# A change to a kernel

A Trainium2 kernel in Tile. Each change is traced through the code before it is run; then its result is given, and at the end why.

## The inputs

From the reference program:

~~~python
D_MODEL = 1024
BATCH = 1
SEQ = 1024
DEPTH = 1
DEC_BATCH = 1
DEC_SEQ = 32
PAST_LEN = 512
CHUNK = 64
Q_BLOCK = 128
EPS = 1e-6
GLA_HEADS = 4
GLA_DK = D_MODEL // 2 // GLA_HEADS
GLA_DV = D_MODEL // GLA_HEADS
GLA_KEY = GLA_HEADS * GLA_DK
GLA_VAL = GLA_HEADS * GLA_DV
GLA_RANK = 16
GLA_TAU = 16.0
DIFF_HEADS = 8
DIFF_HD = D_MODEL // (2 * DIFF_HEADS)
DIFF_VD = 2 * DIFF_HD
DIFF_QK = DIFF_HEADS * 2 * DIFF_HD
DIFF_VAL = DIFF_HEADS * DIFF_VD
ROT_DIM = DIFF_HD // 4
ROPE_THETA = 500000.0
IN_SIZES = (GLA_KEY, GLA_KEY, GLA_VAL, GLA_RANK, GLA_VAL,
            DIFF_QK, DIFF_QK, DIFF_VAL, DIFF_VAL,
            D_MODEL, D_MODEL)
IN_TOTAL = sum(IN_SIZES)
IN_SPLITS = tuple(int(s) for s in np.cumsum(IN_SIZES)[:-1])
kernel_name = 'hybrid_gla_diffattn_stream_step'
F32 = jnp.float32
_drawn_inputs = setup_inputs
def setup_inputs(seed: int = 0) -> dict:
    key = jax.random.key(seed)
    ks = jax.random.split(key, 20)
    n = jax.random.normal
    return {
        'x_prompt': n(ks[0], (BATCH, SEQ, D_MODEL), F32),
        'x_sample': n(ks[1], (DEC_BATCH, DEC_SEQ, D_MODEL), F32),
        'cache_diff_k': n(ks[2], (DEPTH, DEC_BATCH, PAST_LEN, DIFF_HEADS, DIFF_VD), F32),
        'cache_diff_v': n(ks[3], (DEPTH, DEC_BATCH, PAST_LEN, DIFF_HEADS, DIFF_VD), F32),
        'state_gla': n(ks[4], (DEPTH, DEC_BATCH, GLA_HEADS, GLA_DK, GLA_DV), F32),
        'pre_norm_g': 1.0 + 0.05 * n(ks[5], (DEPTH, D_MODEL), F32),
        'w_in': n(ks[6], (DEPTH, D_MODEL, IN_TOTAL), F32) * D_MODEL ** -0.5,
        'gla_w_a2': n(ks[7], (DEPTH, GLA_RANK, GLA_KEY), F32) * GLA_RANK ** -0.5,
        'gla_b_a': 0.1 * n(ks[8], (DEPTH, GLA_KEY), F32),
        'gla_norm_g': 1.0 + 0.05 * n(ks[9], (DEPTH, GLA_DV), F32),
        'diff_lambda_q1': 0.1 * n(ks[10], (DEPTH, DIFF_HD), F32),
        'diff_lambda_k1': 0.1 * n(ks[11], (DEPTH, DIFF_HD), F32),
        'diff_lambda_q2': 0.1 * n(ks[12], (DEPTH, DIFF_HD), F32),
        'diff_lambda_k2': 0.1 * n(ks[13], (DEPTH, DIFF_HD), F32),
        'diff_subln_g': 1.0 + 0.05 * n(ks[14], (DEPTH, DIFF_VD), F32),
        'w_proj_gla': n(ks[15], (DEPTH, GLA_VAL, D_MODEL), F32) * GLA_VAL ** -0.5,
        'w_proj_diff': n(ks[16], (DEPTH, DIFF_VAL, D_MODEL), F32) * DIFF_VAL ** -0.5,
        'w_out': n(ks[17], (DEPTH, D_MODEL, D_MODEL), F32) * D_MODEL ** -0.5,
        'post_norm_g': 1.0 + 0.05 * n(ks[18], (DEPTH, D_MODEL), F32),
    }
def setup_inputs(seed=0):
    import zlib
    import numpy as np
    out = dict(_drawn_inputs(seed))
    spreads = {}
    factors = {}
    for name, (base, spread) in spreads.items():
        noise = np.random.default_rng([zlib.crc32(name.encode()), seed]).standard_normal(out[name].shape)
        drawn = base * np.exp(spread * noise) if base else spread * noise
        out[name] = __import__('jax').numpy.asarray(drawn.astype(out[name].dtype))
    for name, factor in factors.items():
        out[name] = (out[name] * factor).astype(out[name].dtype)
    return out
~~~

## The kernel

This version passes the check below. Parts that the changes do not touch are left out, as marked.

~~~python
import math
from contextlib import ExitStack, nullcontext
import numpy as np
import concourse.bass as bass
import concourse.tile as tile
from concourse import mybir
from concourse._compat import with_exitstack
from concourse.masks import make_identity
F32 = mybir.dt.float32
F32R = mybir.dt.float32r
I32 = mybir.dt.int32
AF = mybir.ActivationFunctionType
# ... lines 13 to 16 left out
P = 128
NP = 1024
NS = 32
T = NP + NS
D = 1024
KT = D // P
PAST = 512
GH, GDV = 4, 256
DH, HD = 8, 64
NQ = NP // P
EPS = 1e-6
WC = 352
CHUNKS = [(c * WC, WC) for c in range(T // WC)]
TAU = 16.0
GATE_LIM = 60.0
LAM_INIT = 0.8 - 0.6 * math.exp(0.0)
LEVELS = [64, 32, 16, 8, 4, 2, 1]
# ... lines 34 to 48 stand in the diff
        self.t = 0.0
        self.at = {}
        self.banks = {k: [0.0] * n for k, n in banks.items()}
        self.held = []
    def mark(self, event):
        self.at[event] = self.t
    def free(self, tag, latency):
        self.held.remove(tag)
        self.banks[tag].append(self.t + latency)
    def divide(self, banks):
        assert not self.held
        self.banks = {k: [self.t] * n for k, n in banks.items()}
    def _ready(self, step):
        _, needs, banks = step
        r = max([self.at.get(e, math.inf) + lat for e, lat in needs], default=0.0)
# ... lines 64 to 68 left out
    def run(self, heads, until=lambda: False):
# ... lines 70 to 72 left out
        while not until():
# ... lines 74 to 77 left out
            pick = next((i for i, r in enumerate(ready) if r <= self.t), None)
# ... lines 79 to 82 left out
            cost, _, banks = heads[pick][1]
# ... lines 84 to 93 left out
def hybrid_step_kernel(ctx: ExitStack, tc: tile.TileContext, a):
    nc = tc.nc
    mm = nc.tensor.matmul
    act = nc.scalar.activation
    ve = nc.vector
    dma = nc.sync.dma_start
    st = nc.sync.dma_start
    def pool(name, bufs=1, **kw):
        return tc.alloc_tile_pool(name=name, bufs=bufs, **kw)
    dram = ctx.enter_context(tc.tile_pool(name="dram", bufs=1, space=DRAM))
    cst = ctx.enter_context(tc.tile_pool(name="cst", bufs=1))
# ... lines 105 to 118 left out
    def dbank(name):
        return bank_of("s", name)
    def tbank(name):
        return bank_of("t", name)
    def obank(name):
        return bank_of("o", name)
    divide(BANKS)
    ident = cst.tile([P, P], F32, name="ident")
    make_identity(nc, ident)
    eps = cst.tile([P, 1], F32, name="eps")
    ve.memset(eps, EPS)
    mhalf = cst.tile([P, 4], F32, name="mhalf")
    nc.gpsimd.memset(mhalf, -0.5)
    def rsqrt_mean(s, w, n, cnt):
        ve.tensor_scalar(s[0:w, 0:n], s[0:w, 0:n], 1.0 / cnt, EPS, op0=ALU.mult, op1=ALU.add)
# ... lines 134 to 143 stand in the diff
    ygd = dram.tile([KT, P, T], F32, name="ygd")
    ydd = dram.tile([KT, P, T], F32, name="ydd")
    thd = dram.tile([2, KT, P, T], F32, name="thd")
    ptd = dram.tile([KT, P, T], F32, name="ptd")
    msd = dram.tile([DH, NP], F32, name="msd")
    rsd = dram.tile([DH, NP], F32, name="rsd")
    def x_pair(name):
        return [xp.tile([P, n, 2, T], F32R, tag=f"x{n}", name=f"{name}{n}") for n in (6, 2)]
    X = x_pair("X")
    xs = [X[k // 6][:, k % 6] for k in range(KT)]
    wp = pool("wp", bufs=2)
    v1 = pool("v1")
    ssx = v1.tile([P, NQ + 1], F32, name="ssx")
    xrs = {}
    def norm_square(i):
        t0 = i * P
        w = P if i < NQ else NS
        xn = v1.tile([P, D], F32, tag="xn", bufs=2, name="xn")
        dma(xn[0:w], a["xn"][t0 : t0 + w, :])
        xr = v1.tile([P, KT, P], F32, tag="xr", bufs=2, name="xr")
        dma(xr[:, :, 0:w], a["xT"][i] if i < NQ else a["xTs"])
        if i == 0:
            dma(vecs, a["vecs"])
        s = ssx[0:w, i : i + 1]
        act(xn[0:w], xn[0:w], AF.Square, accum_out=s)
        rsqrt_mean(ssx[:, i : i + 1], w, 1, D)
        xrs[i] = xr
    def norm_scale(i):
        w = P if i < NQ else NS
        ps = tbank("ps_n")
        mm(ps[:, 0:w], ssx[0:w, i : i + 1].to_broadcast([w, P]), ident[0:w, 0:w], start=True, stop=True)
        return xrs[i], ps, i * P, w
    def norm_apply(xr, ps, t0, w, g):
        lo, n = (0, 6) if g == 0 else (6, 2)
        for k in range(lo, lo + n):
            ve.scalar_tensor_tensor(xr[:, k, 0:w], xr[:, k, 0:w], g_pre[:, k : k + 1], ps[:, 0:w],
                                    op0=ALU.mult, op1=ALU.mult)
        act(X[g][:, :, 0, t0 : t0 + w], xr[:, lo : lo + n, 0:w], AF.Copy)
    def norm_low(xr, ps, t0, w, g):
        lo, n = (0, 6) if g == 0 else (6, 2)
        ve.tensor_tensor(X[g][:, :, 1, t0 : t0 + w], xr[:, lo : lo + n, 0:w], X[g][:, :, 0, t0 : t0 + w].bitcast(F32),
                         op=ALU.subtract)
    def norm_tile(i):
        s = norm_scale(i)
        for step in (norm_apply, norm_low):
# ... lines 189 to 195 stand in the diff
    def sample_mm(ps, pair, wh, wl):
        mm(ps[0:64], pair[:, 0, :], wh[:, 0, :], start=True, stop=False)
        for k in range(KT):
# ... lines 199 to 206 stand in the diff
    def sample_tiled(ps, x, w):
        for k in range(KT):
            r = k % 4 * NS
            mm(ps[r : r + NS], x[:, k, :], w[:, k, :], start=k < 4, stop=k >= 4, tile_position=(0, r))
    def sample_sum(dst, ps):
        act(dst, ps[32:64], AF.Copy)
        for r in (0, 64, 96):
            ve.tensor_tensor(dst, ps[r : r + NS], dst, op=ALU.add)
    wrs = {}
    def value_weights(u):
        wr = wrs[u] = v1.tile([P, KT, 512], F32, tag="wr", name="wr")
        wh = v1.tile([P, KT, 512], F32R, tag="wh", bufs=2, name="wh")
        wl = v1.tile([P, KT, 512], F32R, tag="wl", bufs=2, name="wl")
        for k in range(0, KT, 2):
            k2 = slice(k, k + 2)
            dma(wr[:, k2], a["wv"][u, :, k2])
            yield wh, wl
            act(wh[:, k2], wr[:, k2], AF.Copy)
            yield wh, wl
            ve.tensor_tensor(wl[:, k2], wr[:, k2], wh[:, k2].bitcast(F32), op=ALU.subtract)
            yield wh, wl
    def value_tile(u, i, ps):
        t0 = i * P
        dst = (gvd if u < 2 else a["newv"])[:, (u % 2) * 512 : (u % 2) * 512 + 512]
        vo = v1.tile([P, 512], F32, tag="vo", bufs=2, name="vo")
        if i < NQ:
            act(vo, ps, AF.Copy)
            st(dst[t0 : t0 + P, :], vo)
        else:
            if u:
                sample_sum(vo[0:32], ps)
            else:
                act(vo[0:32], ps[32:64], AF.Copy)
                ve.tensor_tensor(vo[0:32], ps[0:32], vo[0:32], op=ALU.add)
            st(dst[NP:T, :], vo[0:32])
    def value_mm(i, wh, wl, meanwhile=lambda: None):
        ps = bank("ps_v")
# ... lines 244 to 290 left out
    with tc.manual_schedule(engines={E.PE, E.Activation, E.DVE, E.Pool}):
# ... lines 292 to 314 left out
        ps = bank("ps_v")
        def first(p, ks):
            for k in ks:
                mm(ps, xs[k][:, p == 1, 0:P], wv[p == 2][:, k, :], start=(p == k == 0), stop=(p == 2 and k == KT - 1))
        first(0, range(6))
        first(1, range(6))
# ... lines 321 to 324 left out
        for p, ks in ((0, (6, 7)), (1, (6, 7)), (2, range(8))):
            first(p, ks)
# ... lines 327 to 330 left out
        nxt = weights(1)
        for i in range(1, NQ + 1):
            value_tile(0, i - 1, ps)
            if i == NQ:
                xsm = sample_pair(xs, "xsm")
            def meanwhile():
                norm_tile(i + 1)
                if i < NQ - 1:
                    norm_square(i + 2)
                if i in (3, 4, 5, 6):
# ... lines 341 to 355 stand in the diff
        le = cst.tile([P, 2], F32, name="le")
        act(le, ls, AF.Exp)
        neglam = cst.tile([P, 1], F32, name="neglam")
        ve.tensor_tensor(neglam, le[:, 1:2], le[:, 0:1], op=ALU.subtract)
        ve.tensor_scalar(neglam, neglam, LAM_INIT, None, op0=ALU.subtract)
        coef = cst.tile([P, 1], F32, name="coef")
        ve.memset(coef, 1.0)
        for r in (32, 96):
            ve.tensor_copy(coef[r : r + 32], neglam[r : r + 32])
        wv = nxt
    for u in range(1, 4):
        ps = bank("ps_v")
        sample_tiled(ps, xsw, wrs[u])
        value_tile(u, NQ, ps)
        nxt = list(value_weights(u + 1))[-1] if u < 3 else None
        for i in range(NQ):
# ... lines 372 to 375 left out
    v1.release()
    tp = pool("tp", side="right", reuse_waits="tile")
    divide(BANKS_GLA)
    S = Order({tag: n for tag, (n, _) in BANKS_GLA.items()})
    def odd(pl, k, n, **kw):
        return pl.tile([P, k * n + 32], F32R, **kw)[:, 16 : 16 + k * n].rearrange("p (k n) -> p k n", k=k)
    def wtile(b):
        wr = wp.tile([P, KT, P], F32, tag="wr", bufs=1, name="wr")
        dma(wr, a["w128"][b])
        wh = odd(wp, KT, P, tag="wh", name="wh")
        act(wh, wr, AF.Copy)
        wl = odd(wp, KT, P, tag="wl", name="wl")
        nc.gpsimd.tensor_tensor(wl, wr, wh.bitcast(F32), op=ALU.subtract)
        return wh, wl
    def proj(w, src, evac):
        wh, wl = w
        for t0, n in CHUNKS:
            ps = bank("ps_w")
            for k in range(KT):
                mm(ps[:, :n], wh[:, k, :], src[k][:, 0, t0 : t0 + n], start=(k == 0), stop=False)
                mm(ps[:, :n], wl[:, k, :], src[k][:, 0, t0 : t0 + n], start=False, stop=False)
                mm(ps[:, :n], wh[:, k, :], src[k][:, 1, t0 : t0 + n], start=False, stop=(k == KT - 1))
            evac(ps[:, :n], slice(t0, t0 + n))
    def fill(jobs, src):
        w = wtile(jobs[0][0])
        for ji, (b, event, begin, needs) in enumerate(jobs):
            wh, wl = w
            evac = done = None
            for t0, n in CHUNKS:
                ps = None
                for k in range(KT):
                    if k % N["fill"] == 0:
                        yield 0.45 * N["fill"], (needs if ps is None else []), (["pj"] if ps is None else [])
                        if evac is None:
                            if ji + 1 < len(jobs):
                                w = wtile(jobs[ji + 1][0])
                            evac, done = begin()
                        if ps is None:
                            ps = bank("ps_w")
                    mm(ps[:, :n], wh[:, k, :], src[k][:, 0, t0 : t0 + n], start=(k == 0), stop=False)
                    mm(ps[:, :n], wl[:, k, :], src[k][:, 0, t0 : t0 + n], start=False, stop=False)
                    mm(ps[:, :n], wh[:, k, :], src[k][:, 1, t0 : t0 + n], start=False, stop=(k == KT - 1))
                with tc.high_priority(offset=N["evac"]):
                    evac(ps[:, :n], slice(t0, t0 + n))
                S.free("pj", W["w_pj"])
            done()
            S.mark(event)
    def silu_into(dst):
        def evac(ps, sl):
            act(dst[:, sl], ps, AF.Tanh, scale=0.5)
            ve.scalar_tensor_tensor(dst[:, sl], dst[:, sl], 1.0, ps, op0=ALU.add, op1=ALU.mult)
        return evac
    def gate_job(b, w, j):
        def begin():
            th = rp.tile([P, T], F32, tag="gate", name="gate")
            return (lambda ps, sl: act(th[:, sl], ps, AF.Tanh, scale=0.5)), (lambda: st(thd[w, j], th))
        return b, ("gate", w, j), begin, []
# ... lines 433 to 438 stand in the diff
            store[h] = gp.tile([P, T], F32, tag=name, name=name)
            return (lambda ps, sl: act(store[h][:, sl], ps, AF.Copy, scale=scale)), (lambda: None)
        return b, (name, h), begin, needs
    def gla_silu_job(h, e):
        def begin():
            gsg[h, e] = tp.tile([P, T], F32, tag=f"sg{e}", name="sg")
            return silu_into(gsg[h, e]), (lambda: None)
        return BLK_GG + 2 * h + e, ("sg", h, e), begin, [(("gla", h - 1), 0.0)] if h else []
    def gla_prep(h):
        b = tp.tile([P, T], F32, tag="b", name="b")
        t1 = gp.tile([P, T], F32, tag="t1", name="t1")
        t2 = gp.tile([P, T], F32, tag="t2", name="t2")
        for t0, n in CHUNKS:
            yield 0.15, [], ["s"]
            sl = slice(t0, t0 + n)
            ps = dbank("ps_z")
# ... lines 455 to 457 left out
            S.free("s", W["z_s"])
        S.mark(("z", h))
        act(t1, t1, AF.Exp, scale=-1.0)
        act(t1, t1, AF.Ln, bias=1.0)
        ve.tensor_tensor(t2, t2, t1, op=ALU.subtract)
        for c0 in range(0, T, P):
            n = min(P, T - c0)
            ve.tensor_tensor_scan(b[:, c0 : c0 + n], ones[:, :n], t2[:, c0 : c0 + n], 0.0, op0=ALU.mult, op1=ALU.add)
        fm = gp.tile([P, 1], F32, tag="fm", name="fm")
        ve.tensor_reduce(fm, b, axis=AX.X, op=ALU.min)
        yield 0.1, [(("z", h), W["z"])], ["t"]
        pf = tbank("pf")
        nc.tensor.transpose(pf[0:1, 0:P], fm, ident)
        f1 = gp.tile([1, 1], F32, tag="f1", name="f1")
        ve.tensor_reduce(f1, pf[0:1, 0:P], axis=AX.X, op=ALU.min)
        fl = gp.tile([1, 1], I32, tag="fl", name="fl")
        ve.tensor_scalar(fl, f1, -TAU * GATE_LIM, None, op0=ALU.is_lt)
        S.free("t", W["pf_t"])
        act(t1, b, AF.Exp, scale=1.0 / TAU)
        ve.tensor_scalar(t2, b, -TAU * GATE_LIM, None, op0=ALU.max)
        act(t2, t2, AF.Exp, scale=-1.0 / TAU)
        yield 0.05, [(("q", h), W["gq"]), (("k", h), W["gk"])], []
        q, k = gq[h], gk[h]
        qh = gp.tile([P, T], F32R, tag="qh", bufs=2, name="qh")
        ql = gp.tile([P, T], F32R, tag="ql", bufs=2, name="ql")
        kh = gp.tile([P, T], F32R, tag="kh", name="kh")
        kl = gp.tile([P, T], F32R, tag="kl", name="kl")
        ve.tensor_tensor(t1, q, t1, op=ALU.mult)
        act(qh, t1, AF.Copy)
        ve.tensor_tensor(ql, t1, qh.bitcast(F32), op=ALU.subtract)
        ve.tensor_tensor(t2, k, t2, op=ALU.mult)
        act(kh, t2, AF.Copy)
        ve.tensor_tensor(kl, t2, kh.bitcast(F32), op=ALU.subtract)
# ... lines 491 to 506 left out
        ps = tbank("ps_as")
# ... lines 508 to 514 left out
    def gla_exact(h):
        q, k, b, qh, ql, ar, fl = gst8[h]
        en = mybir.EngineType
        pv = nc.gpsimd
        flag = nc.values_load(fl[0:1, 0:1], engines=[en.PE, en.Activation, en.Pool, en.SP], min_val=0, max_val=1)
        with tc.If(flag > 0):
            for li, half in enumerate(LEVELS + [0]):
                mask = gp.tile([P, P], F32, tag="sm", name="mask")
                dma(mask, a["masks"][li])
                if half:
# ... lines 525 to 530 left out
                    for dst, i0, i1, src in ((e1, bv, ref, q), (e2, ref, bv, k)):
                        dv = dst[:, :ncol].rearrange("p (c s) -> p c s", s=blk)
# ... lines 533 to 553 left out
    def gla_head(h):
        q, k, b, qh, ql, ar, fl = gst8[h]
        ah = gp.tile([P, 9, P], F32R, tag="ah", name="ah")
        al = gp.tile([P, 9, P], F32R, tag="al", name="al")
# ... lines 558 to 567 left out
        act(b, b, AF.Exp, scale=1.0 / TAU)
        ve.tensor_tensor(k, k, b, op=ALU.mult)
# ... lines 570 to 572 left out
        for c0, n, w in ((8, 1, NS), (0, 4, P), (4, 4, P)):
# ... lines 574 to 577 left out
            pv = ps[0:w, 0 : n * P].rearrange("p (c s) -> p c s", s=P)
# ... lines 579 to 583 left out
        def load_v(pr):
            n, w = (2, P) if pr < 4 else (1, NS)
            vr = tp.tile([P, 2, GDV], F32, tag="vr", name="vr")
            vh = gp.tile([P, 2, GDV], F32R, tag="vh", bufs=2, name="vh")
            vl = gp.tile([P, 2, GDV], F32R, tag="vl", bufs=2, name="vl")
            dma(vr[0:w, 0:n, :], gvd[pr * 2 * P : pr * 2 * P + n * w, h * GDV : (h + 1) * GDV]
                .rearrange("(c p) e -> p c e", p=w))
            act(vh[0:w, 0:n], vr[0:w, 0:n], AF.Copy)
            nc.gpsimd.tensor_tensor(vl[0:w, 0:n], vr[0:w, 0:n], vh[0:w, 0:n].bitcast(F32), op=ALU.subtract)
            S.mark(("v", h, pr))
            vq[pr] = vh, vl
        load_v(4)
        for grp in (2, 0, 1):
# ... lines 597 to 610 left out
            for c in cs:
# ... lines 612 to 616 left out
                vh, vl = vq[c // 2]
                vh, vl = vh[0:w, c % 2, :], vl[0:w, c % 2, :]
# ... lines 619 to 638 left out
                po = obank("po")
# ... lines 640 to 655 left out
            for e in range(2):
# ... lines 657 to 665 left out
                st(ygd[h * 2 + e, :, tsl], yt[:, : n * w])
        S.mark(("gla", h))
    gates = [(BLK_MB + j, 1, j) for j in range(KT)] + [(BLK_MA + j, 0, j) for j in range(KT)]
    first = lambda: tc.high_priority(offset=N["first"])
    PE = {mybir.EngineType.PE}
    def prep_thread():
        for h in range(GH):
            if h:
                yield 0.0, [(("kd", h - 1), 0.0)], []
            yield from gla_prep(h)
            yield 0.4, [(("a", h), W["a"])], []
            gla_exact(h)
            S.mark(("if", h))
    def gla_thread():
        for h in range(GH):
            yield 0.0, [(("if", h), 0.0)], []
            yield from gla_head(h)
    jobs = []
    for h in range(GH + 1):
        if h:
            jobs += [gla_silu_job(h - 1, 0), gla_silu_job(h - 1, 1)]
        if h < GH:
            jobs += [gla_job(BLK_GQ + h, h, gq, "q", float(P ** -0.5), [(("if", h - 1), 0.0)] if h else []),
                     gla_job(BLK_GK + h, h, gk, "k", 1.0, [(("kt", h - 1, 4), 0.0)] if h else [])]
        jobs += [gate_job(*gates.pop(0)) for _ in range(GATES_GLA[h])]
    with tc.manual_schedule(engines=PE):
        left = S.run([[gla_thread(), None, first], [prep_thread(), None, nullcontext],
                      [fill(jobs, xs), None, nullcontext]],
                     until=lambda: ("on", GH - 1, 1) in S.at and jobs[-1][1] in S.at)
    gp.release()
    divide(BANKS)
    S.divide({tag: n for tag, (n, _) in BANKS.items()})
    dp = pool("dp", reuse_waits="tile")
    ct = dp.tile([P, T], F32, name="ct")
    dma(ct, a["ropec"])
    stb = dp.tile([P, T], F32, name="stb")
# ... lines 702 to 710 stand in the diff
    smp = tp.tile([P, 32, NS], F32, tag="b", name="smp")
    pT = smp[:, 0:10, :].rearrange("p (c h) t -> p c h t", h=2)
    vsm = smp[:, 10:18, :].rearrange("p (h a) t -> p h (a t)", h=2)
    ys = smp[:, 18:20, :].rearrange("p a t -> p (a t)")
    def sam(n, h):
        return smp[:, 20 + 4 * n + h % 4, :]
    dqs, dks, dsg = {}, {}, {}
    def parts(n, cnt):
        return [slice(i * n // cnt, (i + 1) * n // cnt) for i in range(cnt)]
    SC = HD ** -0.5
    def rot_job(b, event, needs, split):
        def begin():
            r = dp.tile([P, T], F32, tag="rr", name="rr")
            def done():
                for m in range(2):
                    o = m * HD
                    dma(sw[o : o + 8], r[o + 8 : o + 16])
                    dma(sw[o + 8 : o + 16], r[o : o + 8])
                nc.gpsimd.tensor_tensor(sw, sw, stb, op=ALU.mult)
                for c in parts(T, N["rr"]):
                    ve.tensor_tensor(r[:, c], r[:, c], ct[:, c], op=ALU.mult)
                for c in parts(T, N["rr"]):
                    ve.tensor_tensor(r[:, c], r[:, c], sw[:, c], op=ALU.add)
# ... lines 734 to 814 stand in the diff
        ve.scalar_tensor_tensor(pt[0][:, 0:w], pt[0][:, 0:w], sm[:, 0:1], pt[1][:, 0:w], op0=ALU.mult, op1=ALU.add)
# ... lines 816 to 822 stand in the diff
            att = {}
            yield 0.0, [(("dq", h), 0.0), (("dk", h), 0.0)], []
            yield from diff_scores(h, 0, att)
            if fin is not None:
                yield from fin
            vr = tp.tile([P, NQ, P], F32, tag="sg1", name="vr")
            dma(vr, a["newv"][0:NP, h * P : h * P + P].rearrange("(c p) e -> p c e", p=P))
            vh = odd(dp, NQ, P, tag="vh", name="vh")
            vl = odd(dp, NQ, P, tag="vl", name="vl")
            act(vh, vr, AF.Copy)
            nc.gpsimd.tensor_tensor(vl, vr, vh.bitcast(F32), op=ALU.subtract)
            S.mark(("dv", h))
            osb = tp.tile([P, NP], F32, tag="o", name="osb")
            sqo = rp.tile([P, NP], F32, tag="gst", name="sqo")
            for i in range(NQ):
                g = i // 2
                if i + 1 < NQ:
                    yield from diff_scores(h, i + 1, att)
                p, lat = att.pop(i)
                if i % 2 == 0:
                    ah = dp.tile([P, NQ, 256], F32R, tag="ah", name="ah")
                    al = dp.tile([P, NQ, 256], F32R, tag="al", name="al")
                dsl = slice((i % 2) * P, (i % 2) * P + P)
                for j0 in range(0, i + 1, 4):
                    nj = min(4, i + 1 - j0)
                    yield 0.11 * nj, [(("p", h, i), lat)], ["t"]
                    ps = tbank("ps_t")
                    for j in range(j0, j0 + nj):
                        nc.tensor.transpose(ps[:, (j - j0) * P : (j - j0 + 1) * P], p[:, j * P : j * P + P], ident)
                    pv = ps[:, : nj * P].rearrange("p (c s) -> p c s", s=P)
                    act(ah[:, j0 : j0 + nj, dsl], pv, AF.Copy)
                    ve.tensor_tensor(al[:, j0 : j0 + nj, dsl], pv, ah[:, j0 : j0 + nj, dsl].bitcast(F32),
                                     op=ALU.subtract)
                    S.free("t", W["tr_t"])
# ... lines 857 to 874 stand in the diff
        def ctile(h, shape, name):
            return (tp, rp)[h % 2].tile(shape, F32, tag=("vr", "a2s")[h % 2], name=name)
        def load_k(h):
            kc = ctile(h, [P, PAST], "kc")
            dma(kc, a["cachek"][h])
            S.mark(("kc", h))
            return kc
        def load_v(h):
            vcs = ctile(h, [P, 4, P], "vcs")
            dma(vcs, a["cachev"][:, h * P : h * P + P].rearrange("(c p) e -> p c e", p=P))
            dma(vsm[0:NS, h % 2], a["newv"][NP:T, h * P : h * P + P])
            S.mark(("sv", h))
            return vcs
# ... lines 888 to 908 stand in the diff
            sm = tp.tile([P, 1], F32, tag="sm", name="sm")
            act(p, ps[:, 0:w], AF.Exp, bias=nm, accum_out=sm)
            S.free("s", W["ss_s"])
            r1 = tp.tile([P, 1], F32, tag="r1", name="r1")
            ve.reciprocal(r1, sm)
            ve.tensor_tensor(r1, r1, coef, op=ALU.mult)
            ve.tensor_scalar(p, p, r1, None, op0=ALU.mult)
            S.mark(("sp", h0))
            for c0, n, kw in ((0, 4, P), (4, 1, NS)):
                yield 0.11 * n, [(("sp", h0), W["sp"])], ["t"]
                pt = tbank("ps_st")
                for c in range(c0, c0 + n):
                    nc.tensor.transpose(pt[0:kw, (c - c0) * P : (c - c0 + 1) * P], p[:, c * P : c * P + kw], ident)
                pv = pt[0:kw, 0 : n * P].rearrange("p (c h m t) -> p c h m t", h=2, m=2, t=NS)
                act(pT[0:kw, c0 : c0 + n], pv[:, :, :, 0, :], AF.Copy)
                ve.tensor_tensor(pT[0:kw, c0 : c0 + n], pv[:, :, :, 1, :], pT[0:kw, c0 : c0 + n], op=ALU.add)
# ... lines 925 to 939 stand in the diff
            ve.tensor_scalar(os_, os_, ss, None, op0=ALU.mult)
            S.mark(("so", h0))
            yield 0.1, [(("so", h0), W["so"])], ["t"]
            pt = tbank("ps_so")
            nc.tensor.transpose(pt[:, 0:64], os_, ident[0:64, 0:64])
            for h in hs:
                y = ys[:, (h - h0) * NS : (h - h0 + 1) * NS]
                ve.scalar_tensor_tensor(y, pt[:, (h - h0) * NS : (h - h0 + 1) * NS], gs_half, sgs[h],
                                        op0=ALU.mult, op1=ALU.mult)
                st(ydd[h, :, NP:T], y)
            S.free("t", W["so_t"])
    jobs = []
    for h in range(-1, DH):
        need = [(("qk", h - 1), 0.0)] if h >= 1 else []
        n = GATES_DIFF[h + 1]
        if h + 1 < DH:
            jobs.append(rot_job(BLK_DQ + h + 1, ("dq", h + 1), need, split_q(h + 1)))
# ... lines 957 to 964 stand in the diff
                             [fill(jobs, xs), None, nullcontext]],
                     until=lambda: ("pv", DH - 1, 3) in S.at and jobs[-1][1] in S.at)
    dp.release()
    yp = pool("yp", reuse_waits="tile")
    ytiles = [yp.tile([P, 2, T], F32R, tag=f"y{k}", name=f"y{k}") for k in range(KT)]
    lp_ = pool("ldp", reuse_waits="tile")
    def ld(name):
        return lp_.tile([P, T], F32, tag="ld", bufs=3, name=name)
    def load_split(src, dst, stage, scale=lambda k, r: None):
        for k in range(KT):
            r = stage(k)
            dma(r, src[k])
            scale(k, r)
            y = dst[k]
            act(y[:, 0, :], r, AF.Copy)
            ve.tensor_tensor(y[:, 1, :], r, y[:, 0, :].bitcast(F32), op=ALU.subtract)
    load_split(ygd, ytiles, lambda k: ld("ygr"))
    tha = {}
    def load_tha(j):
        if j < KT:
            tha[j] = ld("tha")
            dma(tha[j], thd[0, j])
    def pg_evac(j):
        def evac(ps, sl):
            ve.scalar_tensor_tensor(tha[j][:, sl], tha[j][:, sl], 1.0, ps, op0=ALU.add, op1=ALU.mult)
        return evac
    def pg_first():
# ... lines 992 to 995 left out
        for j, k in sorted(((j, k) for j in range(2) for k in range(KT)), key=lambda e: (e[1] + N["lead"] * e[0], e[0])):
            yield 1.36, [(("qk", DH - 1), W["yg0"] + W["yg"] * k)], [] if b else ["pj", "pj", "s", "s"]
            if not b:
                d = [dbank("ps_w") for _ in range(2)]
# ... lines 1000 to 1014 left out
        yield from fill([pg_job(j) for j in range(2, KT)], ytiles)
    def pg_job(j):
        def begin():
            def done():
                st(ptd[j], tha[j])
                load_tha(j + 2)
            return pg_evac(j), done
        return BLK_PG + j, ("pg", j), begin, []
    with tc.manual_schedule(engines=PE):
        S.run(left + [[pg_first(), None, nullcontext]])
    tp.release()
# ... lines 1026 to 1028 left out
    dma(gpost, a["gpost"].to_broadcast([P, D]))
# ... lines 1030 to 1032 left out
    dma(rs, msd)
    act(rs, rs, AF.Ln, bias=eps[0:DH])
    act(rs, rs, AF.Exp, scale=-0.5)
    st(rsd, rs)
    rsb = {}
    def scale(k, r):
        if k % 2 == 0:
            rsb[0] = cp.tile([P, 2, NP], F32, tag="cwh", name="rsb")
            dma(rsb[0], rsd[k : k + 2, :].unsqueeze(0).to_broadcast([P, 2, NP]))
        ve.tensor_tensor(r[:, 0:NP], r[:, 0:NP], rsb[0][:, k % 2], op=ALU.mult)
    load_split(ydd, yd, lambda k: cp.tile([P, T], F32, tag=("cwr", "cwl")[k % 2], name="ydr"), scale)
    mg = []
    for j in range(KT):
        th = ld("thb")
        dma(th, thd[1, j])
        pt = ld("ptl")
        dma(pt, ptd[j])
        y = yp.tile([P, 2, T], F32R, tag=f"y{j}", name=f"m{j}")
        def evac(ps, sl, th=th, pt=pt, y=y):
            ve.scalar_tensor_tensor(th[:, sl], th[:, sl], 1.0, ps, op0=ALU.add, op1=ALU.mult)
            ve.tensor_tensor(pt[:, sl], pt[:, sl], th[:, sl], op=ALU.add)
            act(y[:, 0, sl], pt[:, sl], AF.Copy, scale=0.5)
# ... lines 1055 to 1061 stand in the diff
        wr = cp.tile([P, KT, 256], F32, tag="cwr", name="cwr")
        dma(wr, a["wout"][u])
        if u == 0:
            wh = cp.tile([P, KT, 256], F32R, tag="cwh", name="cwh")
            wl = cp.tile([P, KT, 256], F32R, tag="cwl", name="cwl")
        else:
            wh, wl = (C[:, n, 16 : 16 + KT * 256].rearrange("p (k n) -> p k n", k=KT) for n in (2 * u - 2, 2 * u - 1))
        for k in range(0, KT, 2):
            k2 = slice(k, k + 2)
            act(wh[:, k2], wr[:, k2], AF.Copy)
            ve.tensor_tensor(wl[:, k2], wr[:, k2], wh[:, k2].bitcast(F32), op=ALU.subtract)
# ... lines 1073 to 1078 stand in the diff
    ogw = [wp.tile([P, D], F32, tag=t, name=f"ogw{t}{n}") for t in ("wh", "wl") for n in range(2)]
    og += ogw
    ssq = op.tile([P, 9, 4], F32, name="ssq")
    for u in range(4):
        wh, wl = cw[u]
        csl = slice(u * 256, u * 256 + 256)
        raw = cp.tile([P, KT, 256], F32, tag="cwr", name="raw")
        dma(raw, a["wout"][u])
        for i in range(NQ + 1):
            t0 = i * P
            w = P if i < NQ else NS
            ps = (bank, dbank)[i % 2]("ps_c")[:, 0:256]
            if i < NQ:
                for k in range(KT):
                    mm(ps, mg[k][:, 0, t0 : t0 + P], wh[:, k, :], start=(k == 0), stop=False)
                    mm(ps, mg[k][:, 1, t0 : t0 + P], wh[:, k, :], start=False, stop=False)
                    mm(ps, mg[k][:, 0, t0 : t0 + P], wl[:, k, :], start=False, stop=(k == KT - 1))
                src = ps
            else:
                sample_tiled(ps, mgs, raw)
                tl = op.tile([NS, 256], F32, tag="tl", name="tl")
                sample_sum(tl, ps)
                src = tl
            sqj = op.tile([P, 256], F32, tag="sqj", name="sqj")
            act(sqj[0:w], src[0:w], AF.Square, accum_out=ssq[0:w, i, u : u + 1])
            ve.tensor_tensor(og[i][0:w, csl], src[0:w], gpost[0:w, csl], op=ALU.mult)
            if u == 3:
                xn = op.tile([P, D], F32, tag="xn", bufs=3, name="xn")
                dma(xn[0:w], a["xn"][t0 : t0 + w, :])
# ... lines 1108 to 1110 left out
                for half in (slice(0, 512), slice(512, D)):
                    ve.scalar_tensor_tensor(og[i][0:w, half], og[i][0:w, half], s1[0:w], xn[0:w, half],
                                            op0=ALU.mult, op1=ALU.add)
# ... lines 1114 to 1119 left out
_IN_OFF = np.cumsum([0, 512, 512, 1024, 16, 1024, 1024, 1024, 1024, 1024, 1024, 1024])
# ... lines 1121 to 1123 left out
def _shape_constants():
# ... lines 1125 to 1138 left out
    for h in LEVELS:
        same = (i[:, None] // (2 * h)) == (i[None, :] // (2 * h))
        first = (i[:, None] % (2 * h)) < h
# ... lines 1142 to 1145 left out
def kernel(**inputs):
# ... lines 1147 to 1151 left out
    gq, gk, gv, gr, gg, dq, dk, dv, dg, ma, mb = [w[:, _IN_OFF[i] : _IN_OFF[i + 1]] for i in range(11)]
# ... lines 1153 to 1189 left out
~~~

## The check

Each version is built for the chip and then run in the instruction-level simulator with its race detector on. The run must end, and the outputs must be finite and agree with the reference within bounds. A version can fail by a data race, a semaphore race, a deadlock, NaN or inf, wrong values, a read of memory that it has not written, or a refusal by the build. The simulator fills memory that was never written with NaN and refuses most reads of bytes that still belong to an earlier tile. Tile gives a tile its slot at its first write; tiles of one tag take their slots in the order in which the code first writes them, while other ready work may be reordered; a deadlock over slots is found when the kernel is built.

## Change 1, to the kernel above

~~~diff
--- before.py
+++ after.py
@@ -34,15 +34,15 @@
 BLK_GQ, BLK_GK, BLK_GG, BLK_DQ, BLK_DK, BLK_DG, BLK_MA, BLK_MB = 0, 4, 8, 16, 24, 32, 40, 48
 BLK_PG, BLK_PD = 56, 64
 GATES_GLA = [0, 1, 1, 1, 1]
-GATES_DIFF = [2, 1, 1, 1, 1, 1, 1, 2, 2]
-N = {"fin": 1, "rr": 3, "q": 2, "k": 4, "fill": 2, "first": 200, "evac": 1200, "lead": 2}
+GATES_DIFF = [1, 1, 1, 1, 1, 1, 1, 1, 3]
+N = {"rr": 3, "split": 2, "fill": 2, "first": 200, "evac": 1200, "lead": 2}
 W = {
     "w_pj": 1.5, "z_s": 6.02, "z": 15.1, "a": 0.07, "pf_t": 0.58, "gk": 0.6, "gq": 4.35, "qk": 8.01,
     "a_t": 1.14, "as_t": 0.79, "kd": 3.96, "kt_t": 0.3, "kt": 8.05, "v": 3.97, "s_s": 0.37, "st": 1.91,
     "po_o": 0.67, "sg": 0.65, "on": 6.76, "y_t": 0.64, "pv": 1.41, "m_o": 1.54, "dq": 7.76, "dk": 14.32,
-    "tr_t": 2.27, "dv": 5.65, "at": 2.45, "pv_o": 1.1, "sdg": 1.84, "sdk": 21.35, "kc": 7.45, "ss_s": 3.69,
+    "tr_t": 2.27, "dv": 5.65, "at": 2.45, "pv_o": 1.6, "sdg": 1.84, "sdk": 21.35, "kc": 7.45, "ss_s": 3.69,
     "sp": 7.1, "st_t": 1.14, "sv": 3.44, "spt": 0.43, "so_o": 3.58, "so": 4.1, "so_t": 0.72, "yg0": 4.48,
-    "yg": 1.18, "pg_b": 1.72, "sm": 1.98, "sm_w": 0.00141, "sm_s": 2.25, "p": 2.4, "p_w": 0.00204,
+    "yg": 1.18, "pg_b": 1.72, "p": 4.2, "p_w": 0.0042, "s_s0": 1.5, "s_w0": 0.0024, "s_s1": 0.3, "s_w1": 0.0012, "dg": 2.5,
 }
 class Order:
     def __init__(self, banks):
@@ -134,10 +134,6 @@
         nc.gpsimd.tensor_tensor(s[0:w, 0:n], s[0:w, 0:n], mhalf[0:w, 0:n], op=ALU.pow)
     one_h = cst.tile([P, P], F32, name="one_h")
     ve.memset(one_h, 1.0 / P)
-    causal = cst.tile([P, P], F32, name="causal")
-    ve.memset(causal, 1.0)
-    nc.gpsimd.affine_select(causal, causal, pattern=[[1, P]], compare_op=ALU.is_ge, fill=0.0,
-                            base=0, channel_multiplier=-1)
     vecs = cst.tile([P, 40], F32, name="vecs")
     g_pre, b_gate, g_gla, g_sub = vecs[:, 0:8], vecs[:, 8:12], vecs[:, 12:14], vecs[:, 14:15]
     gvd = dram.tile([T, D], F32, name="gvd")
@@ -189,7 +185,7 @@
             for g in range(2):
                 step(*s, g)
     def sample_pair(src, name):
-        t = cst.tile([P, KT, 2 * NS], F32R, tag="pair", name=name)
+        t = v1.tile([P, KT, 2 * NS], F32R, tag="pair", name=name)
         for k in range(KT):
             nc.gpsimd.tensor_copy(t[:, k, :].rearrange("p (s n) -> p s n", s=2), src[k][:, :, NP:T].bitcast(F32))
         return t
@@ -199,8 +195,8 @@
             mm(ps[0:32], pair[:, k, 0:NS], wl[:, k, :], start=False, stop=False)
         for k in range(1, KT):
             mm(ps[0:64], pair[:, k, :], wh[:, k, :], start=False, stop=(k == KT - 1))
-    def sample_whole(src, name):
-        t = cst.tile([P, 2, KT, NS], F32, tag="pair", name=name)[:, 0]
+    def sample_whole(src, pl, name):
+        t = pl.tile([P, 2, KT, NS], F32, tag="pair", name=name)[:, 0]
         for k in range(KT):
             nc.gpsimd.tensor_tensor(t[:, k], *(src[k][:, n, NP:T].bitcast(F32) for n in range(2)), op=ALU.add)
         return t
@@ -341,15 +337,15 @@
                     weights(3 if i < 6 else 2)
             ps = value_mm(i, *wv, meanwhile)
         value_tile(0, NQ, ps)
-        xsw = sample_whole(xs, "xsw")
+        xsw = sample_whole(xs, v1, "xsw")
         wgs = gate_weights()
         gg_half = cst.tile([P, 2], F32, name="gg_half")
         ve.tensor_scalar(gg_half, g_gla, 0.5, None, op0=ALU.mult)
         gs_half = cst.tile([P, 1], F32, name="gs_half")
         ve.tensor_scalar(gs_half, g_sub, 0.5 * (1.0 - LAM_INIT), None, op0=ALU.mult)
-        lv = cst.tile([P, 4, HD], F32, name="lv")
+        lv = v1.tile([P, 4, HD], F32, name="lv")
         dma(lv, a["lamv"].unsqueeze(0).to_broadcast([P, 4, HD]))
-        lp = cst.tile([P, 2, HD], F32, name="lp")
+        lp = v1.tile([P, 2, HD], F32, name="lp")
         ve.tensor_tensor(lp, lv[:, 0:2, :], lv[:, 2:4, :], op=ALU.mult)
         ls = cst.tile([P, 2], F32, name="ls")
         ve.tensor_reduce(ls, lp, axis=AX.X, op=ALU.add)
@@ -433,6 +429,10 @@
     gp = pool("gp", reuse_waits="tile")
     ones = gp.tile([P, P], F32, name="ones")
     ve.memset(ones, 1.0)
+    causal = gp.tile([P, P], F32, name="causal")
+    ve.memset(causal, 1.0)
+    nc.gpsimd.affine_select(causal, causal, pattern=[[1, P]], compare_op=ALU.is_ge, fill=0.0,
+                            base=0, channel_multiplier=-1)
     gq, gk, gsg, gst8 = {}, {}, {}, {}
     def gla_job(b, h, store, name, scale, needs):
         def begin():
@@ -702,9 +702,8 @@
     dma(stb, a["ropes"])
     sw = dp.tile([P, T], F32, name="sw")
     nc.gpsimd.memset(sw, 0.0)
-    for n, dt, tags in ((T, F32, ("rr",)), (NP, F32R, ("q00", "q10")), (NP, F32, ("p0", "p0", "p1")),
-                        (NP + 32, F32R, ("vh", "vl")), (NQ * 256, F32R, ("ah", "al")),
-                        (NP, F32R, ("k0", "k1", "kl0", "kl1", "q01", "q11"))):
+    for n, dt, tags in ((T, F32, ("rr", "sg")), (NP, F32R, ("qh0", "ql0", "kh0", "kl0", "qh1", "ql1", "kh1", "kl1")),
+                        (NP, F32, ("p0", "p0", "p1")), (NP + 32, F32R, ("vh", "vl")), (NQ * 256, F32R, ("ah", "al"))):
         for tag in tags:
             dp.tile([P, n], dt, tag=tag, bufs=tags.count(tag), name="first")
     qsam, ksam, sgs = {}, {}, {}
@@ -734,81 +733,65 @@
                 split(r)
             return (lambda ps, sl: act(r[:, sl], ps, AF.Copy)), done
         return b, event, begin, needs
+    def split(h, r, tag, scale):
+        hi = dp.tile([P, NP], F32R, tag=f"{tag}h{h % 2}", name=f"{tag}h")
+        lo = dp.tile([P, NP], F32R, tag=f"{tag}l{h % 2}", name=f"{tag}l")
+        for c in parts(NP, N["split"]):
+            act(hi[:, c], r[:, c], AF.Copy, scale=scale)
+            ve.scalar_tensor_tensor(lo[:, c], r[:, c], scale, hi[:, c].bitcast(F32), op0=ALU.mult, op1=ALU.subtract)
+        return hi, lo
     def split_q(h):
         def f(r):
-            q0 = dp.tile([P, NP], F32R, tag=f"q0{h % 2}", name="q0")
-            q1 = dp.tile([P, NP], F32R, tag=f"q1{h % 2}", name="q1")
-            for c in parts(NP, N["q"]):
-                act(q0[0:64, c], r[0:64, c], AF.Copy, scale=SC)
-                act(q1[64:128, c], r[64:128, c], AF.Copy, scale=SC)
-                ve.scalar_tensor_tensor(q0[64:128, c], r[0:64, c], SC, q0[0:64, c].bitcast(F32),
-                                        op0=ALU.mult, op1=ALU.subtract)
-                ve.scalar_tensor_tensor(q1[0:64, c], r[64:128, c], SC, q1[64:128, c].bitcast(F32),
-                                        op0=ALU.mult, op1=ALU.subtract)
+            dqs[h] = split(h, r, "q", SC)
             qsam[h] = sam(0, h)
             act(qsam[h], r[:, NP:T], AF.Copy, scale=SC)
-            dqs[h] = q0, q1
         return f
     def split_k(h):
         def f(r):
             st(a["newk"][h], r)
-            k0 = dp.tile([P, NP], F32R, tag="k0", name="k0")
-            k1 = dp.tile([P, NP], F32R, tag="k1", name="k1")
-            kl0 = dp.tile([P, NP], F32R, tag="kl0", name="kl0")
-            kl1 = dp.tile([P, NP], F32R, tag="kl1", name="kl1")
-            for c in parts(NP, N["k"]):
-                act(k0[0:64, c], r[0:64, c], AF.Copy)
-                act(k1[64:128, c], r[64:128, c], AF.Copy)
-                ve.tensor_tensor(kl0[0:64, c], r[0:64, c], k0[0:64, c].bitcast(F32), op=ALU.subtract)
-                ve.tensor_tensor(kl1[64:128, c], r[64:128, c], k1[64:128, c].bitcast(F32), op=ALU.subtract)
-            for t, src, dst in ((k0, 0, 64), (k1, 64, 0), (kl0, 0, 64), (kl1, 64, 0)):
-                dma(t[dst : dst + 64].bitcast(F32), t[src : src + 64].bitcast(F32))
+            dks[h] = split(h, r, "k", 1.0)
             ksam[h] = sam(1, h)
             act(ksam[h], r[:, NP:T], AF.Copy)
-            dks[h] = (k0, k1), (kl0, kl1)
         return f
     def dgate_job(h):
         def begin():
-            dsg[h] = tp.tile([P, T], F32, tag="sg0", name="sg")
+            dsg[h] = tp.tile([P, T], F32, tag="sg0", name="sg") if h % 2 else dp.tile([P, T], F32, tag="sg", name="sg")
             def done():
                 sgs[h] = sam(2, h)
                 nc.gpsimd.tensor_copy(sgs[h], dsg[h][:, NP:T])
             return silu_into(dsg[h]), done
-        return BLK_DG + h, ("dg", h), begin, [(("fin", h - 1), 0.0)] if h else []
-    def diff_fin(h, osb, sqo):
-        for n0 in (0, 512):
-            yield 0.86, [(("pv", h, 3), W["pv"])], ["o"]
-            ps = obank("ps_m")
-            mm(ps, one_h, sqo[:, n0 : n0 + 512], start=True, stop=True)
-            act(sqo[0:1, n0 : n0 + 512], ps[0:1], AF.Copy)
-            S.free("o", W["m_o"])
-        st(msd[h : h + 1, :], sqo[0:1, :])
-        yield 0.0, [(("dg", h), 0.0)], []
-        for c in parts(NP, N["fin"]):
-            ve.scalar_tensor_tensor(osb[:, c], osb[:, c], gs_half, dsg[h][:, c], op0=ALU.mult, op1=ALU.mult)
-        st(ydd[h, :, 0:NP], osb)
-        S.mark(("fin", h))
+        return BLK_DG + h, ("dg", h), begin, [(("pv", h - 2, 3), 0.0)] if h >= 2 else []
+    def diff_mean(h, sqo):
+        yield 0.5, [(("pv", h, 3), W["pv"])], ["o"]
+        ps = obank("ps_m")[:, 0:256]
+        for n in range(4):
+            mm(ps[32 * n : 32 * n + 32], one_h[:, 0:32], sqo[:, n * 256 : n * 256 + 256], start=True, stop=True,
+               tile_position=(0, 32 * n))
+        act(sqo[:, 0:256], ps, AF.Copy)
+        S.free("o", W["m_o"])
+        st(msd[h].rearrange("(n t) -> n t", n=4), sqo[0:P:32, 0:256])
     def diff_scores(h, i, out):
         w = (i + 1) * P
         qsl = slice(i * P, i * P + P)
-        qs, (ks, kls) = dqs[h], dks[h]
+        (qh, ql), (kh, kl) = dqs[h], dks[h]
         sm = dp.tile([P, 2], F32, tag="sm", bufs=2, name="sm")
         pt = []
-        soft = W["sm"] + w * W["sm_w"]
-        for m in range(2):
-            cost = sum(max(0.11, min(512, w - n0) / 2200) for n0 in range(0, w, 512)) * 2
-            yield cost, [(("dk", h), W["dk"]), (("dq", h), W["dq"])], ["s"]
-            ps = dbank("ps_s")
-            for n0 in range(0, w, 512):
-                n = min(512, w - n0)
-                mm(ps[:, n0 : n0 + n], qs[m][:, qsl], ks[m][:, n0 : n0 + n], start=True, stop=False)
-                mm(ps[:, n0 : n0 + n], qs[m][:, qsl], kls[m][:, n0 : n0 + n], start=False, stop=True)
+        chunks = [slice(n0, min(n0 + 512, w)) for n0 in range(0, w, 512)]
+        cost = 0.2 + sum(max(0.33, 3 * (c.stop - c.start) / 2200) for c in chunks)
+        yield cost, [(("dk", h), W["dk"]), (("dq", h), W["dq"])], ["s", "s"]
+        pss = [dbank("ps_s") for _ in range(2)]
+        for c in chunks:
+            for n, (x, y) in enumerate(((qh, kh), (qh, kl), (ql, kh))):
+                for m in range(2):
+                    r = slice(m * HD, m * HD + HD)
+                    mm(pss[m][:, c], x[r, qsl], y[r, c], start=(n == 0), stop=(n == 2), tile_position=(m * HD, 0))
+        for m, ps in enumerate(pss):
             ve.memset(ps[0:64, w - 64 : w], -1e30)
             nm = dp.tile([P, 1], F32, tag=f"nm{m}", bufs=2, name="nm")
             ve.tensor_reduce(nm, ps[:, 0:w], axis=AX.X, op=ALU.max, negate=True)
             p = dp.tile([P, NP], F32, tag=f"p{m}", bufs=2 - m, name="p")
             act(p[:, 0:w], ps[:, 0:w], AF.Exp, bias=nm, accum_out=sm[:, m : m + 1])
-            S.free("s", soft + W["sm_s"])
+            S.free("s", W["s_s0"] + m * W["s_s1"] + w * (W["s_w0"] + m * W["s_w1"]))
             pt.append(p)
         ve.reciprocal(sm, sm)
         ve.tensor_scalar(pt[1][:, 0:w], pt[1][:, 0:w], sm[:, 1:2], neglam, op0=ALU.mult, op1=ALU.mult)
@@ -816,7 +799,7 @@
         S.mark(("p", h, i))
         if i == NQ - 1:
             S.mark(("qk", h))
-        out[i] = pt[0], soft + W["p"] + w * W["p_w"]
+        out[i] = pt[0], W["p"] + w * W["p_w"]
     def diff_main():
         fin = None
         for h in range(DH):
@@ -857,18 +840,20 @@
                 S.mark(("at", h, i))
                 if i % 2 == 0:
                     continue
-                yield 0.32 * (i + 0.5), [(("at", h, i), W["at"]), (("dv", h), W["dv"])], ["o"]
+                yield 0.32 * (i + 0.5), [(("at", h, i), W["at"]), (("dv", h), W["dv"]), (("dg", h), W["dg"])], ["o"]
                 po = obank("po")[:, 0:256]
                 for j in range(i + 1):
                     cs = slice(0, 256) if j < i else slice(P, 256)
                     mm(po[:, cs], vh[:, j, :], ah[:, j, cs], start=(j == 0), stop=False)
                     mm(po[:, cs], vh[:, j, :], al[:, j, cs], start=False, stop=False)
                     mm(po[:, cs], vl[:, j, :], ah[:, j, cs], start=False, stop=(j == i))
-                act(sqo[:, g * 256 : g * 256 + 256], po, AF.Square)
-                act(osb[:, g * 256 : g * 256 + 256], po, AF.Copy)
+                gsl = slice(g * 256, g * 256 + 256)
+                act(sqo[:, gsl], po, AF.Square)
+                ve.scalar_tensor_tensor(osb[:, gsl], po, gs_half, dsg[h][:, gsl], op0=ALU.mult, op1=ALU.mult)
                 S.free("o", W["pv_o"])
                 S.mark(("pv", h, g))
-            fin = diff_fin(h, osb, sqo)
+            st(ydd[h, :, 0:NP], osb)
+            fin = diff_mean(h, sqo)
         yield from fin
     def sample_thread():
         w = PAST + NS
@@ -888,21 +873,17 @@
         for h0 in range(0, DH, 2):
             hs = (h0, h0 + 1)
             kcs = [load_k(h) for h in hs]
-            vcs = []
-            for h, kc in zip(hs, kcs):
-                if h == h0:
-                    yield 0.6, [(("dk", h0 + 1), W["sdk"]), (("dg", h0 + 1), W["sdg"]), (("kc", h), W["kc"])], ["s"]
-                    ps = dbank("ps_ss")
-                else:
-                    yield 0.6, [(("kc", h), W["kc"])], []
-                for m in range(2):
-                    r0 = ((h - h0) * 2 + m) * 32
-                    hr = slice(m * HD, m * HD + HD)
-                    mm(ps[r0 : r0 + 32, 0:PAST], qsam[h][hr, :], kc[hr, :], start=True, stop=True,
-                       tile_position=(m * HD, r0))
-                    mm(ps[r0 : r0 + 32, PAST:w], qsam[h][hr, :], ksam[h][hr, :], start=True, stop=True,
-                       tile_position=(m * HD, r0))
-                vcs.append(load_v(h))
+            yield 1.1, [(("dk", h0 + 1), W["sdk"]), (("dg", h0 + 1), W["sdg"])] + [(("kc", h), W["kc"]) for h in hs], ["s"]
+            ps = dbank("ps_ss")
+            for cached in (True, False):
+                for h, kc in zip(hs, kcs):
+                    for m in range(2):
+                        r0 = ((h - h0) * 2 + m) * 32
+                        hr = slice(m * HD, m * HD + HD)
+                        k, c = (kc, slice(0, PAST)) if cached else (ksam[h], slice(PAST, w))
+                        mm(ps[r0 : r0 + 32, c], qsam[h][hr, :], k[hr, :], start=True, stop=True,
+                           tile_position=(m * HD, r0))
+            vcs = [load_v(h) for h in hs]
             nm = tp.tile([P, 1], F32, tag="nm", name="nm")
             ve.tensor_reduce(nm, ps[:, 0:w], axis=AX.X, op=ALU.max, negate=True)
             p = tp.tile([P, w], F32, tag="yt", name="p")
@@ -925,15 +906,15 @@
                 S.free("t", W["st_t"])
             S.mark(("spt", h0))
             os_ = tp.tile([64, P], F32, tag="yt", name="os_")
-            for h in hs:
-                yield 0.6, [(("spt", h0), W["spt"]), (("sv", h), W["sv"])], ["o"]
-                r = slice((h - h0) * 32, (h - h0) * 32 + 32)
-                o = obank("po_s")[r, 0:P]
-                for c in range(4):
-                    mm(o, pT[:, c, h - h0, :], vcs[h - h0][:, c, :], start=(c == 0), stop=False, tile_position=(0, r.start))
-                mm(o, pT[0:NS, 4, h - h0, :], vsm[0:NS, h - h0], start=False, stop=True, tile_position=(0, r.start))
-                act(os_[r], o, AF.Copy)
-                S.free("o", W["so_o"])
+            yield 0.8, [(("spt", h0), W["spt"])] + [(("sv", h), W["sv"]) for h in hs], ["o"]
+            o = obank("po_s")[:, 0:P]
+            for c in range(5):
+                for n in range(2):
+                    kw, v = (P, vcs[n][:, c, :]) if c < 4 else (NS, vsm[0:NS, n])
+                    mm(o[32 * n : 32 * n + 32], pT[0:kw, c, n, :], v, start=(c == 0), stop=(c == 4),
+                       tile_position=(0, 32 * n))
+            act(os_, o[0:64], AF.Copy)
+            S.free("o", W["so_o"])
             ss = tp.tile([64, 1], F32, tag="ss", name="ss")
             act(vsm[0:64, 0], os_, AF.Square, accum_out=ss)
             rsqrt_mean(ss, 64, 1, P)
@@ -957,8 +938,7 @@
         jobs += [gate_job(*gates.pop(0)) for _ in range(min(n, 1))]
         if h + 1 < DH:
             jobs.append(rot_job(BLK_DK + h + 1, ("dk", h + 1), need, split_k(h + 1)))
-        if h >= 0:
-            jobs.append(dgate_job(h))
+            jobs.append(dgate_job(h + 1))
         jobs += [gate_job(*gates.pop(0)) for _ in range(n - 1)]
     with tc.manual_schedule(engines=PE):
         left = S.run(left + [[diff_main(), None, first], [sample_thread(), None, nullcontext],
@@ -1055,7 +1035,6 @@
             ve.scalar_tensor_tensor(y[:, 1, sl], pt[:, sl], 0.5, y[:, 0, sl].bitcast(F32), op0=ALU.mult, op1=ALU.subtract)
         proj(wtile(BLK_PD + j), yd, evac)
         mg.append(y)
-    mgs = sample_whole(mg, "mgs")
     C = xp.tile([P, 6, 2 * T], F32R, tag="x6", name="C")
     cw = []
     for u in range(4):
@@ -1073,6 +1052,7 @@
         cw.append((wh, wl))
     lp_.release()
     op = pool("op", reuse_waits="tile")
+    mgs = sample_whole(mg, op, "mgs")
     oga = xp.tile([P, 4, D], F32, tag="x2", name="oga")
     og = [oga[:, n] for n in range(4)]
     og += [op.tile([P, D], F32, name=f"ogb{n}") for n in range(1)]
~~~

### Trace

1. The hunks in order.
   - Constants: `GATES_DIFF` changes, `N` loses "fin", "q" and "k" and gains "split", and the `W` latencies change.
   - `causal` moves from `cst` to `gp`.
   - `sample_pair` and `sample_whole` take tag "pair" from `v1` or a pool argument. `lv` and `lp` move to `v1`.
   - `dp` "first" tiles: a new "sg" [P,T], and qh/ql/kh/kl by parity, [P,NP] F32R.
   - `split`, `split_q` and `split_k` write high and low parts without the half-swap DMAs.
   - `dgate_job` alternates `tp` "sg0" and `dp` "sg" and waits on `("pv", h-2, 3)`.
   - `diff_mean` replaces `diff_fin` and writes `msd[h]`.
   - `diff_scores` takes two "s" banks at once and uses row tiles.
   - The pv step gates by `dsg` directly and stores `ydd`.
   - The sample thread merges its score and output steps.
   - The job list appends `dgate_job(h + 1)`.
   - `mgs` moves to `op`.

2. Gate counts. `gates = [(BLK_MB + j, 1, j) ...] + [(BLK_MA + j, 0, j) ...]` holds 8 + 8 = 16 entries, taken by `gates.pop(0)`. The GLA loop runs h = 0..4 with `GATES_GLA = [0, 1, 1, 1, 1]` and pops 4. The diff loop runs h = -1..7 with n = `GATES_DIFF[h + 1]`, popping min(n,1) and then n - 1, hence n each trip. The old list gives 2 + 6·1 + 2 + 2 = 12, and 4 + 12 = 16. The new list gives 8·1 + 3 = 11, and 4 + 11 = 15. Trip h = -1 pops one, a middle trip one, and h = 7 three: one before and two in the last line. One entry stays in `gates`.

3. Which entry is left, and does anyone read its result? The pops go from the front, so the sixteenth stays: `(BLK_MA + 7, 0, 7)`. Its job would have run `st(thd[w, j], th)` with w = 0, j = 7. No other printed line writes `thd`. The reader is `dma(tha[j], thd[0, j])` in `load_tha`, guarded by `if j < KT`. `pg_job(j)` runs for j = 2..7 and its `done` calls `load_tha(j + 2)`, so j = 5 calls `load_tha(7)`. Then `pg_evac(7)` computes `(tha[7] + 1) * ps`, which `done` stores to `ptd[7]`.

4. Could an unseen line write that slice? Lines 992 to 995 and 1000 to 1014 are left out, but they are unchanged, and under the old counts `gates` was empty there, so a pop would have raised an error. The passing version filled `thd[0, 7]` only by the sixteenth gate job. The build does not notice a leftover list entry: `until` tests `jobs[-1][1] in S.at`, and the last job is now `("gate", 0, 6)`, which does get marked. So 1056 × 128 floats of DRAM are loaded that were never written. The simulator holds NaN there; carried on, they pass through `ptd[7]` into `pt`, merged tile 7, and every output column.

5. Does the moved `dgate_job` deadlock? The order is dq0, dk0, dg0; dq1, dk1, dg1; dq2 (needs qk 0), dk2, dg2 (needs pv 0,3). Head 0's pv needs `("dg", 0)`, which has no need. Head 7 needs dg7, which needs pv(5,3). No cycle. For the "sg" slot, dg2 begins after pv(0,3) is marked, and the mark follows the `scalar_tensor_tensor` that reads `dsg[0]`, so the reader is already in program order.

6. Do the split tiles get overwritten early? `qh0` of head 2 is written in dq2; it takes the one slot of head 0's `qh0`, and Tile makes its first write wait until head 0's tile has had its last use. The same holds for `kh0` of head 2. Both parts cover partitions 0 to 127 and columns 0 to 1023 in two pieces, so `x[r, qsl]` and `y[r, c]` read written bytes.

7. Do the two row tiles in `diff_scores` collide? m = 0 uses position (0,0) and m = 1 uses (64,0). Per the Trainium skill's PSUM page, different row tiles must not write one bank at once. Each m has its own `dbank`, taken as `["s", "s"]` and freed twice, so the banks differ. Each 512-column chunk is one bank with start at n = 0 and stop at n = 2; no two groups are open in one bank and quadrant.

8. `diff_mean`: four matmuls write 32 rows each at column positions 0, 32, 64, 96 of one bank, all with start. The zero region is bank × quadrants written, as the PSUM page states, so none clears another. The copy back into `sqo[:, 0:256]` follows the matmuls that read it. The DMA `sqo[0:P:32, 0:256]` steps partitions in dim 0 and gives 4 × 256 values, matching `msd[h]`.

9. Merged sample matmuls: scores put each (h, m) in its own quadrant, so each quadrant sees one row tile. In `po_s`, n = 0 and n = 1 go to quadrants 0 and 1; the groups interleave but their start flags act on different quadrants. `act(os_, o[0:64])` reads exactly the written rows. `load_v` reuses the `kc` slots after all score matmuls that read them are written in the code.

10. Moved tiles. `xsw` is read by `sample_tiled` before `v1.release()` in the printed lines; `gate_weights` is left out. `mgs` is written after `op` opens and before its reads. `cst` loses 2048 + 1024 + 512 + 512 = 4096 bytes and `dp` gains 1056·4 = 4224, so the diff phase grows by 128 bytes net; the total cannot be formed from the printed lines.

11. Weighing. The scheduling and bank changes close. The gate count does not: one of sixteen gate blocks is never computed, and its DRAM slice is read on every schedule. Possible space trouble is only unknown. The forecast is a read of never-written memory, at the load of `thd[0, 7]`; the NaN that fills it would be the visible form if the read itself is let through.

Verdict before the run: it reads memory that it has not written, or goes out of bounds (chance of passing: 4 in 100).

### Result

The version produced NaN or inf.

~~~text
NonfiniteError: thd_81 has 135168 nan elements, 100%
~~~

## Trying a fix

Step 4 found this fault. The message's 135168 elements, 100% of them NaN, are the 128 × 1056 of one `[P, T]` slice; `thd_81` is likely the tile read for `thd[0, 7]`. `GATES_DIFF` must sum to 12, so that all sixteen entries of `gates` are popped.

~~~diff
--- before.py
+++ after.py
@@ -35,5 +35,5 @@
 BLK_PG, BLK_PD = 56, 64
 GATES_GLA = [0, 1, 1, 1, 1]
-GATES_DIFF = [1, 1, 1, 1, 1, 1, 1, 1, 3]
+GATES_DIFF = [2, 1, 1, 1, 1, 1, 1, 1, 3]
 N = {"rr": 3, "split": 2, "fill": 2, "first": 200, "evac": 1200, "lead": 2}
 W = {
~~~

The counts become 4 + 12 = 16, so `(BLK_MA + 7, 0, 7)` gets its job and `thd[0, 7]` is stored before `load_tha(7)`. The added gate job has no need and follows `dgate_job(0)`; it allocates no new tag, so space stays as it was built. What remains is a fault after the NaN read, in the last phase with `mgs` in `op`, or a race that the shifted job order exposes. Both look unlikely. Chance of passing: 87 in 100.

The patched version passed the check.

The pass confirms that a twelfth pop in the diff loop was all that the check wanted; the patched version was not run on a chip. The patch cures the fault: the missing job now runs and is stored. It gives up the change's new first entry, back at 2, and keeps its other list edits. Raising any other entry of `GATES_DIFF` by one, such as the last to 4, would fill the same count.

## Why change 1 failed

The code sets the rule: only an entry's own gate job writes its slice, in `st(thd[w, j], th)`, so the two `GATES` lists together must pop as many entries as `gates` holds. Before the change, `GATES_DIFF` summed to 12 and left the queue empty, which protected the later load.

A chip would be harmed: the load would take whatever HBM held, and `pg_evac(7)` would multiply it into `ptd[7]` and so into the outputs (not run).

The trace in hindsight. The cause was right, but the form ranked first was not: step 11 has "The forecast is a read of never-written memory", whereas the message reports NaN, which the same step named only as the alternative. Steps 2 and 3 decided it.

Step 4 rested partly on left-out lines, reasoning that a pop there would have failed under the old counts; the pass of the patched version agrees with it. Step 10 left the space total open; the patched version differs only in the gate list, so its build settles that doubt, and its pass supports steps 5 to 9 in the simulator only.

To carry over. When a change edits a list of how many queued jobs each stage takes, add up the list against the queue's length and name the entry left over. Then look for a later load of what that job would have stored.
